# A change to a kernel

A Trainium2 kernel in Tile. Each change is traced through the code before it is run; then its result is given, and at the end why.

## The inputs

From the reference program:

~~~python
D_MODEL = 1024
BATCH = 1
SEQ = 256
DEPTH = 2
CHUNK = 64
N_A_LAYERS = DEPTH // 2
N_B_LAYERS = DEPTH - N_A_LAYERS
N_DENSE_FFN = (DEPTH + 1) // 2
N_MOE_FFN = DEPTH // 2
DEEPNORM_ALPHA = (2.0 * DEPTH) ** 0.25
DEEPNORM_BETA = (8.0 * DEPTH) ** -0.25
LN_EPS = 1e-5
RET_HEADS = 4
RET_QK_DIM = D_MODEL // RET_HEADS
RET_V_WIDTH = 2 * D_MODEL
RET_V_DIM = RET_V_WIDTH // RET_HEADS
RET_IN_WIDTH = 2 * D_MODEL + 2 * RET_V_WIDTH
ROPE_BASE = 10000.0
SB_HEADS = 16
SB_HEAD_DIM = D_MODEL // SB_HEADS
SB_QBLOCK = 128
D_FF = 2816
N_EXPERTS = 8
TOP_K = 2
D_EXPERT = 3584
D_MIX = D_MODEL
ATTN_WIDTH = D_MIX // 2
ATTN_HEAD_DIM = 64
ATTN_HEADS = ATTN_WIDTH // ATTN_HEAD_DIM
DILATED_PATTERNS = ((128, 1), (512, 4), (2048, 16))
ROPE_THETA = 10000.0
MLSTM_WIDTH = D_MIX - ATTN_WIDTH
MLSTM_HEADS = 4
MLSTM_HEAD_DIM = MLSTM_WIDTH // MLSTM_HEADS
MLSTM_CHUNK = 128
MLSTM_CONV = 5
PROJ_COLS = 3 * ATTN_WIDTH + 4 * MLSTM_WIDTH + 4 * MLSTM_HEADS
FFN_CONV = 3
def setup_inputs(seed=0):
    out = dict(first_inputs(seed))
    for name, value in second_inputs(seed + 1).items():
        if name != "x":
            out[name + "_2"] = value
    return out
def setup_inputs(seed=0):
    import zlib
    import numpy as np
    out = dict(_drawn_inputs(seed))
    spreads = {}
    factors = {'mlstm_conv_b_2': 2.986, 'mlstm_head_g_2': 2.669, 'ffn_post_g_2': 3.598}
    for name, (base, spread) in spreads.items():
        noise = np.random.default_rng([zlib.crc32(name.encode()), seed]).standard_normal(out[name].shape)
        drawn = base * np.exp(spread * noise) if base else spread * noise
        out[name] = __import__('jax').numpy.asarray(drawn.astype(out[name].dtype))
    for name, factor in factors.items():
        out[name] = (out[name] * factor).astype(out[name].dtype)
    return out
~~~

## The kernel

This version passes the check below. Parts that the changes do not touch are left out, as marked.

~~~python
import math
from contextlib import ExitStack
import numpy as np
import concourse.bass as bass
import concourse.tile as tile
from concourse import mybir
from concourse._compat import with_exitstack
F32 = mybir.dt.float32
F32R = mybir.dt.float32r
BF = mybir.dt.bfloat16
I32 = mybir.dt.int32
U32 = mybir.dt.uint32
AF = mybir.ActivationFunctionType
OP = mybir.AluOpType
PSUM = bass.MemoryType.PSUM
S, D = 256, 1024
KC = D // 128
ALPHA = 4.0 ** 0.25
LN_EPS = 1e-5
RMS_EPS = 1e-6
NEG = -1e30
RH = 4
FT = 22
# ... lines 24 to 29 stand in the diff
        self.pairs = pairs
        self.free = [(pool, "b%d" % i, len(units)) for i in range(count)]
        self.n_load = self.n_h = self.n_l = self.n_get = self.n_done = 0
        self.rt, self.ht, self.held = {}, {}, {}
    def widen(self, slots):
        self.free = slots + self.free
    def take(self, i, name, dt=F32R):
# ... lines 37 to 39 left out
        return s[0].tile([128, UNIT], dt, tag=s[1], name=name), s
    def spare(self, i):
        return sum(i < s[2] for s in self.free)
# ... lines 43 to 56 left out
    def split_h(self):
# ... lines 58 to 63 left out
        self.nc.scalar.activation(h, self.rt[i][0], AF.Copy)
# ... lines 65 to 93 left out
    def done(self):
        self.free += self.held.pop(self.n_done)
        self.n_done += 1
def bcast(ap, n):
    return bass.AP(tensor=ap.tensor, offset=ap.offset, ap=[[0, 128], [1, n]])
def tok(t):
    return slice(t * 128, t * 128 + 128)
def half(f):
    return slice(f * 512, f * 512 + 512)
class Net:
    PAIRS, BUFS = 5, 13
    def __init__(self, ctx, tc, a):
        self.ctx, self.tc, self.nc, self.a = ctx, tc, tc.nc, a
        def pool(name, bufs, **k):
            return ctx.enter_context(tc.tile_pool(name=name, bufs=bufs, **k))
        self.ring = pool("ring", 1)
        self.gl, self.xt, self.xT = pool("gl", 1), pool("xt", 1), pool("xT", 1)
        self.sm = pool("sm", 2)
        self.ps = pool("ps", 1, space=PSUM)
        ctx.enter_context(tc.manual_schedule())
    def prepare(self, units):
        self.W = Stream(self.nc, self.ring, self.PAIRS, self.BUFS, units)
    def psA(self):
        return self.ps.tile([128, 2, 512], F32, tag="A", name="pa", bufs=2)
    def psP(self, shape, dt=F32):
        return self.ps.tile(shape, dt, tag="P", name="pp", bufs=4)
    def small(self, n, tag):
        return self.sm.tile([128, n], F32, tag=tag, name=tag)
    def load(self, pool, ap, shape, name):
        t = pool.tile(shape, F32, tag=name, name=name)
        self.nc.gpsimd.dma_start(t, ap)
        return t
    def consts(self):
# ... lines 127 to 130 left out
        self.slot = self.load(gl, a["c_slot"], [128, 128], "slot")
# ... lines 132 to 135 left out
        wr = self.sm.tile([128, KC, E], F32, tag="z", name="wr")
        nc.gpsimd.dma_start(wr, a["moe_w_router"])
        self.wr = gl.tile([128, KC, 2 * E], F32R, name="wrs")
        nc.gpsimd.tensor_copy(self.wr[:, :, :E], wr)
        nc.gpsimd.tensor_tensor(self.wr[:, :, E:], wr, self.wr[:, :, :E].bitcast(F32), op=OP.subtract)
        self.fold = self.load(gl, a["c_fold"], [2 * E, E], "fold")
        self.rot2 = self.load(gl, a["c_rot2"], [128, 2, 2, 32], "rot2")
        self.eps_ln = gl.tile([128, 1], F32, name="eps_ln")
        nc.vector.memset(self.eps_ln, LN_EPS)
# ... lines 145 to 153 stand in the diff
    def mm3(self, out, pairs):
        n = len(pairs)
        for i, (w, x) in enumerate(pairs):
            self.nc.tensor.matmul(out, lhsT=w, rhs=x, start=(i == 0), stop=(i == n - 1))
    def get8(self):
        return [x.rearrange("p (k c) -> p k c", k=KC) for x in self.W.get()]
    def projA(self, between=None, apart=False):
        h, l = self.get8()
        ps = [self.psP([128, S]) for _ in range(2)] if apart else self.psP([128, 2, S])
        for c in range(2):
            if c and between:
                between(ps)
            s = tok(c)
            self.mm3(ps[c] if apart else ps[:, c, :], [p for k in range(KC) for p in (
# ... lines 168 to 173 stand in the diff
        self.mm3(ps[:, t, :], [p for k in range(KC) for p in (
            (self.xh[:, k, s], h[:, k, :]), (self.xh[:, k, s], l[:, k, :]), (self.xl[:, k, s], h[:, k, :]))])
    def projB(self):
        w = self.get8()
        ps = self.psP([128, 2, 256])
        for t in range(2):
            self.tokB(ps, w, t)
        self.W.done()
        return ps
    def out_unit(self, acc, w, yh, yl, u, t, first, last):
        h, l = (x.rearrange("p (k c) -> p k c", k=2) for x in w)
        s = tok(t)
        for kk in range(2):
            k = 2 * u + kk
            for i, (x, ww) in enumerate(((yh, h), (yh, l), (yl, h))):
                for f in range(2):
                    self.nc.tensor.matmul(acc[:, f, :], lhsT=x[:, k, s], rhs=ww[:, kk, half(f)],
                                          start=(first and kk == 0 and i == 0), stop=(last and kk == 1 and i == 2))
    def proj_out(self, yh, yl, n, joint):
        accs = [self.psA(), self.psA()]
        m = 4
        for u in range(n - m):
# ... lines 196 to 198 left out
            self.W.done()
            self.W.advance()
        self.tail(accs, [(yh, yl, u) for u in range(n - m, n)], n == m, joint)
    def tail(self, accs, items, first, joint, hooks=()):
        m = len(items)
        ws = [self.W.get() for _ in range(m)]
        for i, (yh, yl, u) in enumerate(items):
            if i < len(hooks):
                hooks[i]()
            self.out_unit(accs[0], ws[i], yh, yl, u, 0, first and i == 0, i == m - 1)
        self.W.advance()
        joint.stats(0, accs[0])
        accs[1] = accs[1] or self.psA()
        for i, (yh, yl, u) in enumerate(items):
            self.out_unit(accs[1], ws[i], yh, yl, u, 1, first and i == 0, i == m - 1)
            self.W.done()
# ... lines 215 to 220 left out
    def head(self, joint, table, n=4):
        ws, ps = [], []
        for i in range(n):
            if i == n - 1:
                joint.trans(1)
                self.nc.scalar.preload_act_table_set(table + "_and_others")
            ws.append(self.get8())
            ps.append(self.psP([128, 2, 256]))
            self.tokB(ps[i], ws[i], 0)
        self.W.advance()
        for i in range(n):
# ... lines 232 to 238 stand in the diff
            nc.scalar.activation(x, ps, AF.Copy)
            return x
        def flip(x):
            pt = self.psP([128, 2, S])
            for c in range(2):
                for t in range(2):
                    nc.tensor.transpose(pt[:, c, tok(t)], x[:, t, tok(c)], self.ident)
            return pt
        k = 0
        for ps in first:
            x = copied(ps)
            if last is not None:
                yield flip(last)
            last = x
            k += 1
        ps = self.projA()
# ... lines 255 to 261 stand in the diff
        r = self.small(n, tag)
        self.nc.vector.reciprocal(r, sd)
        return r
# ... lines 265 to 270 stand in the diff
        fh, fl = (x.rearrange("p k s -> p (k s)") for x in (self.xh, self.xl))
        for p in range(4):
            s = half(p)
            nc.sync.dma_start(xr[:, s], a["xT"][:, s])
            nc.sync.dma_start(t[:, s], W.units[0][:, s])
        for p in range(4):
            s = half(p)
            self.split(fh[:, s], fl[:, s], xr[:, s])
            self.split(h[:, s], l[:, s], t[:, s])
        W.ht[0] = (h, l)
        W.held[0] = [sh, sl]
        W.free += [sx, sw]
        W.n_load = W.n_h = W.n_l = 1
        W.fill()
# ... lines 285 to 297 stand in the diff
        nc, tc, a = self.nc, self.tc, self.a
        W = self.W
        with tc.tile_pool(name="r1", bufs=1) as p, tc.tile_pool(name="r2", bufs=2) as w:
            cs = self.load(p, a["c_rot1"], [128, 2, S], "cs")
            ds = p.tile([128, 2, RH, 384], F32, tag="ds", name="ds")
            dec, sc = ds[:, 0], ds[:, 1]
            nc.gpsimd.dma_start(dec, a["c_decay"])
            qk = p.tile([128, 2, RH, 2, S], F32, tag="b0", name="qk")
            v = p.tile([128, 2, 2 * D], F32, tag="b1", name="v")
            onT = p.tile([128, 16, S], F32, tag="b2", name="onT")
            def scores(h):
                ps = self.psP([128, 384])
                for i in range(2):
                    nc.tensor.matmul(ps[:, :256], lhsT=qk[:, 1, h, i, :128], rhs=qk[:, 0, h, i, :],
                                     start=(i == 0), stop=(i == 1))
                for i in range(2):
                    nc.tensor.matmul(ps[:, 256:], lhsT=qk[:, 1, h, i, 128:], rhs=qk[:, 0, h, i, 128:],
                                     start=(i == 0), stop=(i == 1))
                nc.vector.tensor_tensor(sc[:, h, :], ps, dec[:, h, :], op=OP.mult)
            on = {}
            def pv(h, t):
                ps = self.psP([128, 512])
                vs = half(h)
                if t == 0:
                    nc.tensor.matmul(ps, lhsT=sc[:, h, :128], rhs=v[:, 0, vs], start=True, stop=True)
                else:
                    nc.tensor.matmul(ps, lhsT=sc[:, h, 128:256], rhs=v[:, 0, vs], start=True, stop=False)
                    nc.tensor.matmul(ps, lhsT=sc[:, h, 256:], rhs=v[:, 1, vs], start=False, stop=True)
                st = self.sm.tile([128, 6], F32, tag="st1", name="st1")
                nc.vector.bn_stats(st, ps)
                mv = self.small(2, "mv")
                nc.vector.bn_aggr(mv, st)
                r = self.rstd(mv[:, 1:2], self.eps_ln, 1.0)
                on[h, t] = w.tile([128, 512], F32, tag="wk", name="on")
                nc.vector.tensor_scalar(on[h, t], ps, mv[:, 0:1], r, op0=OP.subtract, op1=OP.mult)
            def tr(h, t):
                o = on.pop((h, t))
                ps = self.psP([128, 4, 128])
                for j in range(4):
                    nc.tensor.transpose(ps[:, j, :], o[:, tok(j)], self.ident)
# ... lines 338 to 345 stand in the diff
            for h in range(RH):
                for u in range(2):
                    ps = self.projB()
                    c = h * 512 + u * 256
                    nc.scalar.activation(v[:, :, c:c + 256], ps, AF.Copy)
                    for f in todo:
                        f()
                    todo = []
                    if u == 0:
                        scores(h)
                        if h > 0:
                            pv(h - 1, 0)
                            todo = [lambda h=h: (pv(h - 1, 1), tr(h - 1, 0))]
                    elif h > 0:
                        todo = [lambda h=h: tr(h - 1, 1)]
                    W.advance()
            pv(3, 0)
# ... lines 363 to 375 stand in the diff
                W.advance()
            self.proj_out(yh, yl, 8, joint)
            return joint
    def ffn(self, joint0):
        nc, tc, W = self.nc, self.tc, self.W
        with tc.tile_pool(name="f1", bufs=1) as p, tc.tile_pool(name="f2", bufs=2) as w:
# ... lines 382 to 388 stand in the diff
                self.split(yh[:, j, :], yl[:, j, :], sg)
                W.advance()
            self.proj_out(yh, yl, FT // 2, joint)
            return joint
    def stick(self, joint0):
        nc, tc, a, W = self.nc, self.tc, self.a, self.W
        self.span = ExitStack()
        inner = ExitStack()
        o = self.shared = self.span.enter_context(tc.tile_pool(name="s0", bufs=1))
# ... lines 398 to 400 left out
        p = inner.enter_context(tc.tile_pool(name="s1", bufs=1))
        w = inner.enter_context(tc.tile_pool(name="s2", bufs=2))
# ... lines 403 to 412 left out
        def z(c):
            A = self.psA()
            za[c] = A
            for j in range(2):
                r = slice(64 * j, 64 * j + 64)
                nc.tensor.matmul(A[:, j, :256], lhsT=kT[r, c, :128], rhs=qT[r, c, :], start=True, stop=True)
                nc.tensor.matmul(A[:, j, 256:384], lhsT=kT[r, c, 128:], rhs=qT[r, c, 128:], start=False, stop=True,
                                 skip_group_check=True)
            e = w.tile([128, 2, 384], F32, tag="e", name="e")
            nc.scalar.activation(e, A[:, :, :384], AF.Abs)
            nc.scalar.activation(e, e, AF.Exp, scale=-1.0)
            nc.scalar.activation(e, e, AF.Ln, bias=1.0)
            nc.vector.scalar_tensor_tensor(e, A[:, :, :384], 0.0, e, op0=OP.max, op1=OP.add)
            d = e.rearrange("p j (b t) -> p j b t", b=3)[:, :, 0::2, :]
            nc.gpsimd.tensor_tensor(d, d, mask[:, None, None, :].to_broadcast([128, 2, 2, 128]), op=OP.mult)
            spt[c] = e, [w.tile([128, 2, 384], F32R, tag=x, name=x, bufs=1) for x in ("sh", "sl")]
# ... lines 429 to 432 left out
        def between(c):
            A, sp = za.pop(c), spt.pop(c)
            def mm(o, l, r):
                nc.tensor.matmul(o, lhsT=l, rhs=r, start=False, stop=True, skip_group_check=True)
            for j in range(2):
                mm(A[:, j, :128], self.identb, negb)
                mm(A[:, j, 256:384], self.identb, negb)
            for x in sp:
                for j in range(2):
                    mm(A[:, j, :256], triN, x[:, j, :256])
                    mm(A[:, j, 128:256], oneN, x[:, j, 256:])
                    mm(A[:, j, 256:384], triN, x[:, j, 256:])
            wt[c] = w.tile([128, 2, 384], F32, tag="w", name="w")
            nc.scalar.activation(wt[c], A[:, :, :384], AF.Exp)
        def pv(c):
            x = wt.pop(c)
            ps = self.psP([128, S])
            for j in range(2):
                r = slice(64 * j, 64 * j + 64)
                hd = slice(c * 128 + 64 * j, c * 128 + 64 * j + 64)
                nc.tensor.matmul(ps[r, :], lhsT=v[:, 0, hd], rhs=x[:, j, :256], start=True, stop=False,
                                 skip_group_check=True)
                nc.tensor.matmul(ps[r, 128:], lhsT=v[:, 1, hd], rhs=x[:, j, 256:], start=False, stop=True,
                                 skip_group_check=True)
            self.split(oh[:, c, :], ol[:, c, :], ps)
        first = self.head(joint0, "natural_log_exp")
        for u in range(3):
            nc.scalar.activation(v[:, :, u * 256:u * 256 + 256], next(first), AF.Copy)
            W.advance()
        kx = w.tile([128, 2, 384], F32, tag="w", name="kx")[:, :, :256]
        nc.scalar.activation(kx, next(first), AF.Copy)
        for u in range(1, 8):
            W.advance()
            i = u // 2
            def query(ps, c):
                nc.scalar.activation(qT[:, 2 * i + c, :], ps[c], AF.Copy, scale=0.125)
            def first_block(ps):
                if u == 1:
                    pk = self.psP([128, 2, S])
                    for c in range(2):
                        for t in range(2):
                            nc.tensor.transpose(pk[:, c, tok(t)], kx[:, t, tok(c)], self.ident)
                    nc.scalar.activation(kT[:, :2, :], pk, AF.Copy)
                query(ps, 0)
            if u % 2:
                query(self.projA(first_block, True), 1)
            else:
                nc.scalar.activation(kT[:, 2 * i:2 * i + 2, :], self.projA(), AF.Copy)
# ... lines 481 to 484 left out
            if c > 1:
                pv(c - 2)
            if c > 0:
                between(c - 1)
        W.advance()
        wv, ps = self.get8(), self.psP([128, 2, 256])
# ... lines 491 to 493 left out
        pv(5)
        self.tokB(ps, wv, 1)
        W.done()
        nc.scalar.activation(v[:, :, 768:], ps, AF.Copy)
        between(6)
        parts(7)
        joint = LayerNorm(self, o, w, 2, "kT")
        def last():
            pv(6)
            pv(7)
# ... lines 504 to 506 left out
        self.tail([self.psA(), None], [(oh, ol, u) for u in range(4)], True, joint,
                  [lambda: None, lambda: between(7), last])
        return joint
    def open_moe(self):
        W = self.W
        self.mp = p = self.span.enter_context(self.tc.tile_pool(name="m1", bufs=1))
        self.moe_i = i = W.n_get
        end = i + 6 * E * SL
        W.widen([(p, "yy", i + 44), (p, "acc", i + 46), (p, "more", end)])
        W.fill()
    def moe(self, joint0):
        nc, tc, a, W = self.nc, self.tc, self.a, self.W
        with self.span:
            p, o = self.mp, self.shared
            end = self.moe_i + 6 * E * SL
# ... lines 522 to 524 left out
            def wide(name):
                return o.tile([128, 2, D], F32R, tag=name, name="x3" + name)
            X3[0] = wide("oh"), wide("ol")
# ... lines 528 to 540 left out
            def logits(t):
                ps = self.psP([2 * E, 128])
                self.mm3(ps, [(self.wr[:, k, :], x[:, k, tok(t)]) for k in range(KC) for x in (self.xh, self.xl)])
                nc.scalar.activation(lt[:, t, :], ps, AF.Copy)
                ps = self.psP([128, E])
                nc.tensor.matmul(ps, lhsT=lt[:, t, :], rhs=self.fold, start=True, stop=True)
                nc.scalar.activation(lg[:, t, :], ps, AF.Copy)
            def route(t):
# ... lines 549 to 553 left out
                nc.vector.tensor_tensor(sel[:, t, :], s1[:, 0, t, :], s1[:, 1, t, :], op=OP.add)
            def high_part(t):
                nc.scalar.activation(X3[0][0][:, t, :], x[:, t, :], AF.Copy)
            def low_part(t):
                h, l = X3[0]
                nc.vector.tensor_tensor(l[:, t, :], x[:, t, :], h[:, t, :].bitcast(F32), op=OP.subtract)
            logits(0)
            high_part(0)
            joint0.trans(1)
            route(0)
# ... lines 564 to 570 stand in the diff
            nc.vector.tensor_tensor(pw[:, :, 0:1], top[:, :, 1:2], top[:, :, 0:1], op=OP.subtract)
            nc.scalar.preload_act_table_set("exp_and_others")
            nc.scalar.activation(pw[:, :, 0:1], pw[:, :, 0:1], AF.Exp)
            nc.scalar.preload_act_table_set("silu_and_others")
            ps = self.psP([128, 3, E])
            nc.tensor.matmul(ps[:, 0, :], lhsT=low, rhs=sel[:, 0, :], start=True, stop=True)
# ... lines 577 to 580 left out
            nc.vector.scalar_tensor_tensor(posm, ps[:, :2, :], 1.0, sel, op0=OP.add, op1=OP.mult)
            nc.vector.tensor_scalar(posm, posm, -1.0, None, op0=OP.add)
            def onehot(dst, e, base):
                for t in range(2):
                    if base:
                        nc.vector.tensor_scalar(dst[:, t], slot, float(base), posm[:, t, e:e + 1],
                                                op0=OP.add, op1=OP.is_equal)
                    else:
                        nc.vector.tensor_scalar(dst[:, t], slot, posm[:, t, e:e + 1], None, op0=OP.is_equal)
            PM, XG = {}, {}
            def onehots(pr):
                PM[pr] = p.tile([128, 2, 2, 128], F32R, tag="PM", name="PM", bufs=2)
# ... lines 593 to 598 left out
            def gather(dh, dl, src, n, kk, wide=False):
                A = self.psA() if wide else None
                qs = [A[:, i, :].rearrange("p (j c) -> p j c", j=2) if wide else self.psP([128, 2, n])
                      for i in range(2)]
                for x, q in zip(X3[0], qs):
                    for j in range(2):
                        k = 2 * kk + j
                        for t in range(2):
                            nc.tensor.matmul(q[:, j, :], lhsT=x[:, t, tok(k)], rhs=src(t),
                                             start=(t == 0), stop=(t == 1))
                nc.scalar.activation(dh[:, 2 * kk:2 * kk + 2, :], qs[0], AF.Copy)
                nc.vector.tensor_copy(dl[:, 2 * kk:2 * kk + 2, :], qs[1])
            def regather(new=True):
                if new:
                    X3[0] = wide("oh"), wide("ol")
# ... lines 614 to 616 left out
            def gather_step(pr, kk, wide=False):
                if kk == 0:
                    XG[pr] = self.new_xT() if pr % 2 else (
                        o.tile([128, KC, S], F32R, tag="kT", name="xgh"),
                        p.tile([128, KC, S], F32R, tag="xgl", name="xgl"))
                gather(XG[pr][0], XG[pr][1], lambda t: PM[pr][:, t], 256, kk, wide)
                if kk == 3:
                    n = (2 * pr + 1 if pr < 3 else E) * 6 * SL
                    W.widen([(o, t, self.moe_i + n + (26, 26, 8, -14)[pr]) for t in ("oh", "ol")])
            def gates():
                nc.vector.tensor_scalar(pw[:, :, 1:2], pw[:, :, 0:1], 1.0, None, op0=OP.add)
                nc.vector.reciprocal(pw[:, :, 2:3], pw[:, :, 1:2])
                nc.vector.tensor_tensor(pw[:, :, 3:4], pw[:, :, 0:1], pw[:, :, 2:3], op=OP.mult)
                for t in range(2):
                    nc.vector.tensor_scalar(gate[:, t, :], s1[:, 0, t, :], pw[:, t, 2:3], None, op0=OP.mult)
                    nc.vector.scalar_tensor_tensor(gate[:, t, :], s1[:, 1, t, :], pw[:, t, 3:4], gate[:, t, :],
                                                   op0=OP.mult, op1=OP.add)
            def slot_gate(dst, src, e):
# ... lines 635 to 638 left out
                nc.scalar.activation(dst, q, AF.Copy)
            def back(dst, src):
# ... lines 641 to 643 left out
                nc.scalar.activation(dst, q, AF.Copy)
            def mm_in(q, xh, xl, h, l, k0, nk=4):
                h = h.rearrange("p (k c) -> p k c", k=nk)
                l = l.rearrange("p (k c) -> p k c", k=nk)
                for kk in range(nk):
                    k = k0 + kk
                    for i, (x, ww) in enumerate(((xh, h), (xh, l), (xl, h))):
                        nc.tensor.matmul(q, lhsT=x[:, k, :], rhs=ww[:, kk, :], start=(k == 0 and i == 0),
                                         stop=(k == KC - 1 and i == 2))
            def mm_out(A, hh, hl, h, l, s, k0, nk=2):
                h = h.rearrange("p (k c) -> p k c", k=nk)
                l = l.rearrange("p (k c) -> p k c", k=nk)
                for kk in range(nk):
                    k = k0 + kk
                    for i, (x, ww) in enumerate(((hh, h), (hh, l), (hl, h))):
# ... lines 659 to 662 left out
            def act(g, u, y):
                nc.scalar.activation(y, g, AF.Silu)
                nc.vector.tensor_tensor(y, y, u, op=OP.mult)
# ... lines 666 to 668 left out
            def turn(y, hh, hl):
                q = self.psP([128, 4, 128])
                for j in range(4):
                    nc.tensor.transpose(q[:, j, :], y[:, tok(j)], self.ident)
                self.split(hh, hl, q)
            def scaled(A, sg):
                yy = p.tile([128, 2, D], F32R, tag="yy", name="yy")
                yh, yl = yy[:, 0, :], yy[:, 1, :]
                for q, s in A:
                    nc.scalar.activation(yh[:, s], q, AF.Copy, scale=sg)
                    nc.vector.scalar_tensor_tensor(yl[:, s], q, sg, yh[:, s].bitcast(F32),
                                                   op0=OP.mult, op1=OP.subtract)
                return yh, yl
            def sums(n):
                A = [self.psA() for _ in range(n)]
# ... lines 684 to 686 left out
            def combine(P, yh, yl, t, wide, first=False):
                q = self.psA() if wide else None
                for f in range(2):
                    r = q[:, f, :] if wide else self.psP([128, 512])
                    for i, y in enumerate((yh, yl)):
                        nc.tensor.matmul(r, lhsT=P[:, t, :], rhs=y[:, half(f)], start=(i == 0), stop=(i == 1))
                    if not wide:
                        o = acc[:, t, half(f)]
                        nc.vector.tensor_tensor(o, r, o, op=OP.add)
                if wide:
                    o, q = acc[:, t, :], q.rearrange("p f c -> p (f c)")
                    if first:
                        nc.vector.tensor_copy(o, q)
                    else:
                        nc.vector.tensor_tensor(o, q, o, op=OP.add)
            def overflow():
# ... lines 703 to 705 left out
                gh, gl = (ov_x[:, i * D:i * D + D].rearrange("p (k s) -> p k s", k=KC) for i in range(2))
                P2 = p.tile([128, 2, 2, 128], F32R, tag="PM", name="P2", bufs=2)[:, :, 0]
# ... lines 708 to 714 left out
                X3[0] = wide("oh"), wide("ol")
                with tc.If(most > 128):
                    regather(False)
                    for e in range(E):
                        onehot(P2, e, 128)
                        back(T2, P2)
                        sg = sgate[:, E + e:E + e + 1]
                        ov_r = p.tile([128, UNIT], F32, tag="yy", name="ov_r")[:, :D]
                        slot_gate(sg, P2, e)
# ... lines 724 to 735 left out
                        yh, yl = scaled(A[1], sg)
# ... lines 737 to 740 left out
            for st in [(e, s) for e in range(E) for s in range(SL)] + [None]:
                if st is not None:
# ... lines 743 to 748 left out
                    xh, xl = (t[:, :, tok(e % 2)] for t in XG[e // 2])
                    g = self.psP([128, 512])
                    for hf in range(2):
# ... lines 752 to 754 left out
                        mm_in(g, xh, xl, *W.get(), 4 * hf)
                        W.done()
# ... lines 757 to 773 left out
                if st is not None:
                    u = self.psP([128, 512])
                    for hf in range(2):
                        mm_in(u, xh, xl, *W.get(), 4 * hf)
                        W.done()
# ... lines 779 to 784 left out
                    if e == E - 1 and 2 <= s < 6:
                        c = (slice(None), s // 4, half(s % 2))
                        nc.gpsimd.tensor_scalar(x[c], x[c], ALPHA, None, op0=OP.mult)
                        nc.gpsimd.tensor_tensor(acc[c], acc[c], x[c], op=OP.add)
# ... lines 789 to 822 left out
    def hybrid(self, l, joint0):
        nc, tc, a, W = self.nc, self.tc, self.a, self.W
        with tc.tile_pool(name="h1", bufs=1) as p, tc.tile_pool(name="h2", bufs=2) as w:
# ... lines 826 to 836 left out
            cs = self.rot2
            gs = p.tile([128, 2, KC, 100], F32R, tag="at", name="gs")
            gh, gl = gs[:, 0], gs[:, 1]
            negm = p.tile([128, 2, 128], BF, name="negm")
            qk = p.tile([128, 2, 4, S], F32, tag="qk", name="qk")
# ... lines 842 to 845 left out
            sg = p.tile([128, 2, 512], F32, tag="sg", name="sg")
# ... lines 847 to 885 left out
            at = p.tile([128, 4, 2, S], F32, tag="at", name="at")
            dn = {}
            def rotated(ps):
                x = w.tile([128, 2, 4, 2, 32], F32, tag="cv", name="ro")
                t1, t2 = (w.tile([128, 2, 8, 32], F32, tag="wk", name=n) for n in ("t1", "t2"))
# ... lines 891 to 893 left out
                t1, t2 = (t.rearrange("p t (h i) d -> p t h i d", i=2) for t in (t1, t2))
# ... lines 895 to 906 left out
            def attend(n):
# ... lines 908 to 919 left out
                if n > 0:
                    nc.scalar.activation(at[:, 2 + (n - 1) % 2], A[:, 0, :].rearrange("p (t s) -> p t s", t=2), AF.Copy)
# ... lines 922 to 925 left out
                for t in range(2):
                    nc.vector.tensor_tensor_reduce(x[:, t, :], ps[:, t, :], bias[:, t, :], 1.0, -3e38, op0=OP.add,
                                                   op1=OP.max, accum_out=m[:, t:t + 1])
                nm = self.small(2, "nm")
                nc.vector.tensor_scalar(nm, m, -1.0, None, op0=OP.mult)
# ... lines 931 to 933 left out
            def normalise(n):
# ... lines 935 to 937 left out
                nc.vector.tensor_tensor(x, x, d[:, :, None].to_broadcast([128, 2, S]), op=OP.mult)
            def pv(c):
                ps = self.psP([128, S])
                for j in range(2):
                    hd = slice((2 * c + j) * 64, (2 * c + j) * 64 + 64)
                    for jt in range(2):
                        nc.tensor.matmul(ps[64 * j:64 * j + 64, :], lhsT=v[:, jt, hd], rhs=at[:, 2 + j, jt, :],
                                         start=(jt == 0), stop=(jt == 1), skip_group_check=True)
                self.split(ya[0][:, c, :], ya[1][:, c, :], ps)
            Dt = {}
            def gates(h):
                A = self.psA()
                f, b = h, 32 + h
                def row(r, c0, c1):
                    q = slice(0, 4) if r < 32 else slice(32, 36)
                    return negid[q, r:r + 1].to_broadcast([4, 128]), M[q, c0:c1]
                def mm(o, lr, start):
                    nc.tensor.matmul(o, lhsT=lr[0], rhs=lr[1], start=start, stop=True, skip_group_check=True)
# ... lines 956 to 966 left out
            def mscores(h):
                ps = self.psP([128, 2, S])
                for t in range(2):
                    nc.tensor.matmul(ps[:, t, :], lhsT=mqk[:, 4 + h, tok(t)], rhs=mqk[:, h, :], start=True, stop=True)
                x = Dt[h]
                k = 0.25 * 128.0 ** -0.5
                for i, c0, c1, t, s0 in ((0, 0, 256, 0, 0), (0, 256, 384, 1, 128), (1, 0, 128, 0, 0),
                                         (1, 128, 384, 1, 0)):
                    nc.vector.scalar_tensor_tensor(x[:, i, c0:c1], ps[:, t, s0:s0 + c1 - c0], k, x[:, i, c0:c1],
                                                   op0=OP.mult, op1=OP.mult)
            ssq = p.tile([128, 8], F32, name="ssq")
            def mout(h):
# ... lines 979 to 998 left out
                for t in range(2):
                    y = mix[:, t, tok(h)]
                    nc.vector.tensor_scalar(y, o(0, t)[:, :128], r[:, 0, t:t + 1], None, op0=OP.mult)
                    nc.vector.scalar_tensor_tensor(y, o(1, t)[:, :128], r[:, 1, t:t + 1], y, op0=OP.mult, op1=OP.add)
                    j = w.tile([128, 128], BF, tag="junk1", name="junk1")
                    nc.scalar.activation(j, y, AF.Square, accum_out=ssq[:, 2 * h + t:2 * h + t + 1])
            def conv(ps, i, u):
                y = w.tile([128, 2, S], F32, tag="cv", name="cv")
                ks = [cw[:, 4 * i + 2 * u + c, :] for c in range(2)]
                for c, k in enumerate(ks):
                    nc.scalar.activation(y[:, c, :], ps[:, c, :], AF.Identity, scale=k[:, 2:3], bias=k[:, 5:6])
                return ps, y, ks, mqk[:, 4 * i + 2 * u:4 * i + 2 * u + 2, :]
            def taps(ps, y, ks, dst):
                for j, (o, s) in ((0, (slice(2, S), slice(0, S - 2))), (1, (slice(1, S), slice(0, S - 1))),
                                  (3, (slice(0, S - 1), slice(1, S))), (4, (slice(0, S - 2), slice(2, S)))):
                    for c, k in enumerate(ks):
                        nc.vector.scalar_tensor_tensor(y[:, c, o], ps[:, c, s], k[:, j:j + 1], y[:, c, o],
                                                       op0=OP.mult, op1=OP.add)
                th = w.tile([128, 2, S], F32, tag="wk", name="th")
                nc.scalar.activation(th, y, AF.Tanh, scale=0.5)
                return dst, th, y
            def silu(dst, th, y):
                nc.vector.scalar_tensor_tensor(dst, th, 1.0, y, op0=OP.add, op1=OP.mult)
# ... lines 1022 to 1024 left out
            def mnorm():
                nc.scalar.preload_act_table_set("sqrt_and_others")
                nc.scalar.activation(rs, ssq, AF.Sqrt, scale=4.0 / 128, bias=eps4)
                nc.vector.reciprocal(rs, rs)
            def gated(i, ps):
                c = slice(256 * i, 256 * i + 256)
                nc.scalar.activation(sg[:, :, c], ps, AF.Tanh, scale=0.5)
                nc.vector.scalar_tensor_tensor(sg[:, :, c], sg[:, :, c], 1.0,
                                               hg[:, None, c].to_broadcast([128, 2, 256]), op0=OP.add, op1=OP.mult)
            def mfinal(i):
                for h in (2 * i, 2 * i + 1):
                    for t in range(2):
                        y = mix[:, t, tok(h)]
                        nc.vector.scalar_tensor_tensor(y, y, rs[:, 2 * h + t:2 * h + t + 1], sg[:, t, tok(h)],
                                                       op0=OP.mult, op1=OP.mult)
            first = self.head(joint0, "natural_log_exp")
# ... lines 1041 to 1044 left out
            for u in range(14):
                A = u in (5, 6, 9, 10)
                ps = next(first) if u < 4 else self.projA() if A else self.projB()
                if 0 < u < 5:
                    i = u - 1
                    flip([qk[:, i % 2, i // 2 * 2:i // 2 * 2 + 2]], aq.pop(i), 0, 1.0 if i % 2 else 0.125)
# ... lines 1051 to 1055 left out
                elif u in (4, 8):
                    i = u // 8
                    nc.scalar.activation(v[:, :, i * 256:i * 256 + 256], ps, AF.Copy)
                elif u in (7, 11):
                    i = u // 11
                    nc.scalar.activation(va[:, :, 2 * i:2 * i + 2, :128], ps.rearrange("p t (h d) -> p t h d", h=2),
                                         AF.Copy)
                else:
                    gated(u - 12, ps)
                if u in (7, 9, 11, 13):
                    pv((u - 7) // 2)
# ... lines 1067 to 1074 left out
                if A:
                    silu(*c)
# ... lines 1077 to 1087 left out
            ym = [p.tile([128, 4, S], F32R, tag=x, name="ym") for x in ("va", "qk")]
            def normed(i):
                flip([y[:, 2 * i:2 * i + 2, :] for y in ym], mix, 2 * i)
            self.tail([self.psA(), self.psA()], [(*ya, 0), (*ya, 1), (*ym, 0), (*ym, 1)], True, joint,
                      [lambda: mfinal(1), lambda: normed(0), lambda: normed(1)])
            return joint
    def conv_ffn(self, l, joint0):
        nc, tc, a, W = self.nc, self.tc, self.a, self.W
        with tc.tile_pool(name="c1", bufs=1) as p, tc.tile_pool(name="c2", bufs=2) as w:
            joint = RmsNorm(self, p, w, a["ffn_post_g"][l], a["mix_pre_g"][1] if l == 0 else None)
            cw = self.load(p, a["conv3"][l], [128, 2 * FT, 4], "cw")
            yh = p.tile([128, FT, S], F32R, name="yh")
            yl = p.tile([128, FT, S], F32R, name="yl")
            for j, ps in enumerate(self.features(self.head(joint0, "gelu_apprx_tanh"), FT, w)):
                u = w.tile([128, 2, S], F32, tag="u", name="u")
                for c in range(2):
                    k = cw[:, j + c * FT, :]
                    nc.scalar.activation(u[:, c, :], ps[:, c, :], AF.Identity, scale=k[:, 1:2], bias=k[:, 3:4])
                for c in range(2):
                    k = cw[:, j + c * FT, :]
                    nc.vector.scalar_tensor_tensor(u[:, c, 1:], ps[:, c, :S - 1], k[:, 0:1], u[:, c, 1:],
                                                   op0=OP.mult, op1=OP.add)
                    nc.vector.scalar_tensor_tensor(u[:, c, :S - 1], ps[:, c, 1:], k[:, 2:3], u[:, c, :S - 1],
                                                   op0=OP.mult, op1=OP.add)
                more = W.split_h()
                nc.scalar.activation(u[:, 0, :], u[:, 0, :], AF.Gelu_apprx_tanh)
                nc.vector.tensor_tensor(u[:, 0, :], u[:, 0, :], u[:, 1, :], op=OP.mult)
# ... lines 1115 to 1118 left out
            self.proj_out(yh, yl, FT // 2, joint)
            return joint
class Joint:
    early = (0, 1, 2)
    def __init__(self, net, p, w):
        self.n, self.nc, self.p, self.w = net, net.nc, p, w
    def gains(self, tag, *aps):
        t = self.p.tile([128, 2, D], F32, tag=tag, name="gains")
        for i, ap in enumerate(aps):
            self.nc.gpsimd.dma_start(t[:, i, :], bcast(ap, D))
        return t[:, 0, :], t[:, 1, :]
    def begin(self):
        n = self.n
        self.xo = self.xn = n.x
        self.nc.scalar.preload_act_table_set("sqrt_and_others")
        self.src = {}
    def trans(self, t):
# ... lines 1136 to 1141 stand in the diff
            for j in range(4):
                nc.tensor.transpose(q[:, j, :], src[:, tok(4 * f + j)], n.ident)
            k = slice(4 * f, 4 * f + 4)
            n.split(n.xh[:, k, tok(t)], n.xl[:, k, tok(t)], q)
    def flat(self, acc):
        return acc if len(acc.shape) == 2 else acc.rearrange("p a b -> p (a b)")
class LayerNorm(Joint):
    def __init__(self, net, p, w, i, tag="jg"):
        super().__init__(net, p, w)
        self.g, self.b = self.gains(tag, net.a["ln_g"][i], net.a["ln_b"][i])
    def norm(self, z, dst, t):
# ... lines 1153 to 1158 left out
        for f in range(2):
            s = half(f)
            nc.vector.scalar_tensor_tensor(z[:, s], z[:, s], mv[:, 0:1], self.g[:, s], op0=OP.subtract, op1=OP.mult)
            if f == 0:
                nc.vector.reciprocal(r, sd)
            nc.vector.scalar_tensor_tensor(dst[:, s], z[:, s], r, self.b[:, s], op0=OP.mult, op1=OP.add)
    def stats(self, t, acc):
# ... lines 1166 to 1171 left out
        for f in range(2):
            s = half(f)
            nc.vector.scalar_tensor_tensor(z[:, s], self.xo[:, t, s], ALPHA, acc[:, s], op0=OP.mult, op1=OP.add)
# ... lines 1175 to 1177 left out
class PreNorm:
    def pre(self, t):
# ... lines 1180 to 1182 left out
        junk = n.sm.tile([128, D], BF, tag="junk", name="junk", bufs=1)
        for f in range(2):
            nc.scalar.activation(junk[:, half(f)], x[:, half(f)], AF.Square, accum_out=ss[:, f:f + 1])
        nc.vector.tensor_tensor(ss[:, 2:3], ss[:, 0:1], ss[:, 1:2], op=OP.add)
        r = n.rstd(ss[:, 2:3], n.eps_rms, 1.0 / D)
        z = n.sm.tile([128, D], F32, tag="z", name="z")
        for f in range(2):
            s = half(f)
            nc.vector.scalar_tensor_tensor(z[:, s], x[:, s], r, self.g2[:, s], op0=OP.mult, op1=OP.mult)
        self.src[t] = z
class MoeNorm(LayerNorm, PreNorm):
    def __init__(self, net, p, w, i, pre):
        Joint.__init__(self, net, p, w)
        g = p.tile([128, 2, D], F32, tag="oh", name="jg")
        b = p.tile([128, 2, D], F32, tag="ol", name="jb")
        self.g, self.g2, self.b = g[:, 0, :], g[:, 1, :], b[:, 0, :]
        for t, ap in ((self.g, net.a["ln_g"][i]), (self.b, net.a["ln_b"][i]), (self.g2, net.a["mix_pre_g"][pre])):
            net.nc.gpsimd.dma_start(t, bcast(ap, D))
# ... lines 1201 to 1209 left out
class RmsNorm(Joint, PreNorm):
    def __init__(self, net, p, w, post, pre, tag="jg"):
        super().__init__(net, p, w)
        if pre is None:
            self.g, self.g2 = self.gains(tag, post)[0], None
        else:
            self.g, self.g2 = self.gains(tag, post, pre)
    def stats(self, t, acc):
# ... lines 1218 to 1223 left out
        junk = n.sm.tile([128, D], BF, tag="junk", name="junk", bufs=1)
        nc.scalar.activation(junk, acc, AF.Square, accum_out=ss)
        for f in range(2):
            nc.vector.tensor_tensor(z[:, half(f)], acc[:, half(f)], self.g[:, half(f)], op=OP.mult)
        r = n.rstd(ss, n.eps_rms, 1.0 / D)
        for f in range(2):
            s = half(f)
            nc.vector.scalar_tensor_tensor(self.xn[:, t, s], z[:, s], r, self.xo[:, t, s], op0=OP.mult, op1=OP.add)
            if self.g2 is None:
                nc.sync.dma_start(n.a["out"][tok(t), s], self.xn[:, t, s])
# ... lines 1234 to 1238 left out
def unit_list(a):
    def flat(ap):
        return [ap[i] for i in range(ap.shape[0])]
# ... lines 1242 to 1274 left out
def constants():
# ... lines 1276 to 1281 left out
    c["c_rot1"] = np.stack([np.cos(ang), np.sin(ang)], 1).astype(f)
    inv = (f(10000.0) ** (-np.arange(0, 64, 2, dtype=f) / f(64))).astype(f)
    ang = (np.arange(S, dtype=f)[:, None] * inv[None, :]).astype(f)
    c["c_rot2"] = np.stack([np.cos(ang), np.sin(ang)], 1).astype(f).reshape(2, 128, 2, 32).transpose(1, 0, 2, 3)
# ... lines 1286 to 1306 left out
def layout(i):
    con = np.ascontiguousarray
    def cols(w, order=None):
        n = w.shape[1] // 128
        w = w.reshape(KC, 128, n, 128)
        if order is not None:
            w = w[:, :, order]
        return con(w.reshape(KC, 128, n // 2, 256).transpose(2, 1, 0, 3)).reshape(n // 2, 128, UNIT)
    def rows(w):
        return con(w.reshape(-1, 2, 128, D).transpose(0, 2, 1, 3)).reshape(-1, 128, UNIT)
    inter = np.arange(2 * FT).reshape(2, FT).T.reshape(-1)
# ... lines 1318 to 1320 left out
    o["xT"] = con(x.reshape(S, KC, 128).transpose(2, 1, 0)).reshape(128, UNIT)
# ... lines 1322 to 1328 left out
    o["moe_w_router"] = con(i["moe_w_router"][0].reshape(KC, 128, E).transpose(1, 0, 2))
    w = i["moe_w_in"][0].reshape(E, 2, 4, 128, 2, SL, 512)
    o["moe_w_in"] = con(w.transpose(0, 5, 4, 1, 3, 2, 6)).reshape(E, SL, 2, 2, 128, UNIT)
    w = i["moe_w_out"][0].reshape(E, SL, 2, 2, 128, D)
    o["moe_w_out"] = con(w.transpose(0, 1, 2, 4, 3, 5)).reshape(E, SL, 2, 128, UNIT)
# ... lines 1334 to 1343 left out
    o["w_gate"] = np.zeros((2, 128, KC, 100), wi.dtype)
    o["w_gate"][..., rows_] = wi[:, :, 3584:].reshape(2, KC, 128, 16).transpose(0, 2, 1, 3)
# ... lines 1346 to 1353 left out
    o["conv3"] = con(c3.reshape(2, 4, 2 * FT, 128).transpose(0, 3, 2, 1))
# ... lines 1355 to 1370 left out
~~~

## The check

Each version is built for the chip and then run in the instruction-level simulator with its race detector on. The run must end, and the outputs must be finite and agree with the reference within bounds. A version can fail by a data race, a semaphore race, a deadlock, NaN or inf, wrong values, a read of memory that it has not written, or a refusal by the build. The simulator fills memory that was never written with NaN and refuses most reads of bytes that still belong to an earlier tile. Tile gives a tile its slot at its first write; tiles of one tag take their slots in the order in which the code first writes them, while other ready work may be reordered; a deadlock over slots is found when the kernel is built.

## Change 1, to the kernel above

~~~diff
--- before.py
+++ after.py
@@ -24,6 +24,11 @@
 E = 8
 SL = 7
 UNIT = 2048
+class Lent:
+    def __init__(self, ap):
+        self.ap = ap
+    def tile(self, shape, dt, tag, name):
+        return self.ap if dt == F32 else self.ap.bitcast(dt)
 class Stream:
     def __init__(self, nc, pool, pairs, count, units):
         self.nc, self.units = nc, units
@@ -145,9 +150,8 @@
         self.eps_rms = gl.tile([128, 1], F32, name="eps_rms")
         nc.vector.memset(self.eps_rms, RMS_EPS)
     def new_xT(self):
-        xh = self.xT.tile([128, KC, S], F32R, tag="xh", name="xh")
-        xl = self.xT.tile([128, KC, S], F32R, tag="xl", name="xl")
-        return xh, xl
+        self.xx = x = self.xT.tile([128, 2, KC, S], F32R, tag="x", name="xx")
+        return x[:, 0], x[:, 1]
     def split(self, h, l, src, eng=None):
         self.nc.scalar.activation(h, src, AF.Copy)
         (eng or self.nc.vector).tensor_tensor(l, src, h.bitcast(F32), op=OP.subtract)
@@ -168,6 +172,21 @@
                 (h[:, k, s], self.xh[:, k, :]), (h[:, k, s], self.xl[:, k, :]), (l[:, k, s], self.xh[:, k, :]))])
         self.W.done()
         return ps
+    def projW(self, pool, tag):
+        h, l = self.get8()
+        A = self.psA()
+        x = pool.tile([128, 2, S], F32, tag=tag, name="sum", bufs=2)
+        for c in range(2):
+            s, o = tok(c), A[:, c, :].rearrange("p (j s) -> p j s", j=2)
+            for k in range(KC):
+                self.nc.tensor.matmul(o, lhsT=h[:, k, s], rhs=self.xp[:, :, k, :], start=(k == 0),
+                                      stop=(k == KC - 1))
+                self.nc.tensor.matmul(o[:, 0, :], lhsT=l[:, k, s], rhs=self.xh[:, k, :], start=False,
+                                      stop=(k == KC - 1), skip_group_check=True)
+            self.nc.scalar.activation(x[:, c, :], o[:, 1, :], AF.Copy)
+            self.nc.vector.tensor_tensor(x[:, c, :], o[:, 0, :], x[:, c, :], op=OP.add)
+        self.W.done()
+        return x
     def tokB(self, ps, w, t):
         h, l = w
         s = tok(t)
@@ -232,7 +251,7 @@
             self.tokB(ps[i], ws[i], 1)
             self.W.done()
             yield ps[i]
-    def features(self, first, n, pool):
+    def features(self, first, n, pool, wide=False):
         nc, last = self.nc, None
         def copied(ps):
             x = pool.tile([128, 2, 256], F32, tag="fl", name="fl", bufs=2)
@@ -255,7 +274,7 @@
         yield flip(last)
         yield ps
         for _ in range(n - k - 1):
-            yield self.projA()
+            yield self.projW(pool, "fl") if wide else self.projA()
     def rstd(self, var, eps, scale, n=1, tag="rs"):
         sd = self.small(n, tag + "_sd")
         self.nc.scalar.activation(sd, var, AF.Sqrt, bias=eps, scale=scale)
@@ -265,6 +284,7 @@
     def start(self):
         nc, a = self.nc, self.a
         self.xh, self.xl = self.new_xT()
+        self.xp = self.xx
         W = self.W
         (xr, sx), (t, sw) = W.take(0, "xr", F32), W.take(0, "raw", F32)
         (h, sh), (l, sl) = W.take(0, "wh"), W.take(0, "wl")
@@ -285,13 +305,12 @@
         W.advance()
         self.x = self.xt.tile([128, 2, D], F32, name="x")
         nc.sync.dma_start(self.x, a["x"])
-    def rotary(self, ps, out, cos, sin, scale, pool):
+    def rotary(self, ps, out, cos, sin, pool, own):
         nc = self.nc
-        t1 = pool.tile([128, 2, S], F32, tag="wk", name="t1", bufs=2)
+        t1 = pool.tile([128, 2, S], F32, tag="wk", name="t1", bufs=2) if own else ps
         t2 = pool.tile([128, 2, S], F32, tag="wk", name="t2", bufs=2)
-        for t, cs in ((t1, cos), (t2, sin)):
-            nc.vector.scalar_tensor_tensor(t, ps, scale, cs[:, None, :].to_broadcast([128, 2, S]),
-                                           op0=OP.mult, op1=OP.mult)
+        for t, cs in ((t2, sin), (t1, cos)):
+            nc.vector.tensor_tensor(t, ps, cs[:, None, :].to_broadcast([128, 2, S]), op=OP.mult)
         nc.gpsimd.tensor_tensor(out[:, 0, :], t1[:, 0, :], t2[:, 1, :], op=OP.subtract)
         nc.gpsimd.tensor_tensor(out[:, 1, :], t2[:, 0, :], t1[:, 1, :], op=OP.add)
     def retention(self):
@@ -338,8 +357,9 @@
                 nc.scalar.activation(onT[:, 4 * h:4 * h + 4, tok(t)], ps, AF.Copy)
             for i in range(2):
                 for h in range(RH):
-                    ps = self.projA()
-                    self.rotary(ps, qk[:, i, h], cs[:, 0, :], cs[:, 1, :], 1.0, w)
+                    first = i == h == 0
+                    ps = self.projA() if first else self.projW(w, "wk")
+                    self.rotary(ps, qk[:, i, h], cs[:, 0, :], cs[:, 1, :], w, first)
                     W.advance()
             nc.scalar.preload_act_table_set("sqrt_and_others")
             todo = []
@@ -363,13 +383,16 @@
             yh = p.tile([128, 16, S], F32R, tag="b0", name="yh")
             yl = p.tile([128, 16, S], F32R, tag="b1", name="yl")
             for j in range(8):
-                ps = self.projA(lambda ps: (tr(2, 1), pv(3, 1)) if j == 0 else None)
                 if j < 2:
+                    ps = self.projA(lambda ps: (tr(2, 1), pv(3, 1)) if j == 0 else None)
                     tr(3, j)
                 if j == 0:
                     nc.scalar.preload_act_table_set("silu_and_others")
                     joint = LayerNorm(self, p, w, 0, "ds")
-                sg = w.tile([128, 2, S], F32, tag="wk", name="sg")
+                if j < 2:
+                    sg = w.tile([128, 2, S], F32, tag="wk", name="sg")
+                else:
+                    sg = ps = self.projW(w, "wk")
                 nc.scalar.activation(sg, ps, AF.Silu)
                 nc.vector.tensor_tensor(sg, sg, onT[:, 2 * j:2 * j + 2, :], op=OP.mult)
                 self.split(yh[:, 2 * j:2 * j + 2, :], yl[:, 2 * j:2 * j + 2, :], sg)
@@ -382,7 +405,7 @@
             joint = LayerNorm(self, p, w, 1)
             yh = p.tile([128, FT, S], F32R, name="yh")
             yl = p.tile([128, FT, S], F32R, name="yl")
-            for j, ps in enumerate(self.features(self.head(joint0, "silu"), FT, w)):
+            for j, ps in enumerate(self.features(self.head(joint0, "silu"), FT, w, True)):
                 sg = w.tile([128, S], F32, tag="sg", name="sg")
                 nc.scalar.activation(sg, ps[:, 0, :], AF.Silu)
                 nc.vector.tensor_tensor(sg, sg, ps[:, 1, :], op=OP.mult)
@@ -564,7 +587,8 @@
             low_part(0)
             logits(1)
             high_part(1)
-            W.widen([(self.xT, x, self.moe_i + 70) for x in ("xh", "xl")])
+            lent = self.xT.tile([128, 2, UNIT], F32, tag="x", name="lent")
+            W.widen([(Lent(lent[:, i, :]), None, self.moe_i + 70) for i in range(2)])
             W.pairs = 3
             W.fill()
             route(1)
@@ -1136,6 +1160,7 @@
         n, nc = self.n, self.nc
         if t == 0:
             n.xh, n.xl = n.new_xT()
+            n.xp = n.xx
         src = self.src[t]
         for f in range(2):
             q = n.psA()[:, 0, :].rearrange("p (b c) -> p b c", b=4) if t else n.psP([128, 4, 128])
~~~

### Trace

1. Hunks in order:
- `Lent`: a stand-in pool whose `tile` returns a fixed AP, bitcast when the dtype is not F32.
- `new_xT`: one tile `[128, 2, KC, S]`, tag `x`, replaces tags `xh` and `xl` in the one-buffer pool `xT`. It also sets `self.xx`.
- `projW`: new projection using one `psA` tile (two banks) and an SBUF tile `sum`.
- `features`: a `wide` flag selects `projW(pool, "fl")`.
- `start` and `trans` set `xp`.
- `rotary`: the scale is dropped, the order is sin then cos, and t1 may be `ps` itself.
- `retention`: seven of eight q/k projections and gates j = 2..7 use `projW` with tag `wk`.
- `ffn` passes `True`.
- `moe`: a tile `lent` with tag `x`, two halves given to `W.widen` with limit `moe_i + 70`.

2. `projW` shapes. `h` is `[128, 8, 256]` and `h[:, k, s]` is 128x128. `self.xp[:, :, k, :]` is `[128, 2, 256]` with a middle step of 8*256 = 2048 elements inside one partition row of 4096, so 512 moving columns. `o` is `A[:, c, :]` seen as `[128, 2, 256]`, 512 fp32, exactly one 2 KiB bank. The Trainium skill's PSUM page limits one matmul to one bank and 512 columns, and this meets it. All later steps stay inside the row.

3. Does the accumulation give the three products? For c = 0, k = 0: `start=True` clears the bits of bank 0 and writes h·xh into `o[:, 0]` and h·xl into `o[:, 1]`. The `l` matmul has `start=False` and lands on columns whose bits are now set, so it adds l·xh. At k = 4 both add. At k = 7 the first has `stop=True`, and the second adds once more with `skip_group_check=True`; `last_mm` has no effect on hardware. `o[:, 0]` = (h+l)·xh and `o[:, 1]` = h·xl. Their sum is the same three products as `projA`. For c = 1 the other bank is used, so its `start` clears nothing of bank 0. The group checker sees one start and one stop on unskipped matmuls over the whole bank, which is a well-formed group.

4. Evacuation. ACT writes `x[:, c, :]` from `o[:, 1, :]`, then DVE does `tensor_tensor(x[:, c, :], o[:, 0, :], x[:, c, :])`. Could ACT and DVE meet in one bank? DVE reads the `x` that ACT writes, so it starts after ACT is complete. PE meanwhile writes the other bank. DVE has one PSUM and one SBUF input, which the PSUM page allows. The output is SBUF fp32, so nothing narrow is written to PSUM. The column order `x[:, c, :]` is that of `ps[:, c, :]`.

5. PSUM slots. Tag `A` has two buffers of two banks; tag `P` four. In retention the first use of `A` is now `projW`. Each A tile's last reader is the DVE add of the same call. Gate j = 7 ends before `proj_out` asks for two A tiles, which wait only for earlier adds. In `ffn`, `joint.trans(1)` uses `psA` inside `head` and is drained by `split` before the first wide unit. No A tile waits on a later instruction.

6. Tag `wk`, two slots, q/k phase. Trip 0 (own): t2 is written, then t1, though `tile()` was called t1 first; the slot goes at first write and the code order is consistent. GpSimd reads both, freeing both. Trip 1: `sum` takes one slot, t2 the other. DVE computes t2 = ps·sin before overwriting ps with ps·cos, so the reversed tuple preserves the source. The in-place write has identical ranges, so a two-input elementwise op is safe. `out[:, 0] = t1[0] - t2[1]` and `out[:, 1] = t2[0] + t1[1]` are unchanged, and the removed scale was 1.0. The last trip (i = 1, h = 3) is the same. Then `on` tiles take over.

7. Tag `wk` at the gates. Before j = 0, `on(2,1)` and `on(3,0)` are live. In `between`, `tr(2,1)` frees one and `pv(3,1)` fills it; `tr(3,0)` frees the other for `sg` of j = 0. At j = 1, `tr(3,1)` frees the slot for that `sg`. At j = 2, `projW` waits for `split` of j = 0, already issued. `tr(3, j)` still precedes the read of `onT`. Silu runs in place on `sg`. No cycle.

8. Tag `fl` in `ffn`: both kinds of tile are `[128, 2, 256]` fp32, two buffers. `flip(last)` is issued before the first `sum`. The consumer reads `ps[:, 0, :]` and `ps[:, 1, :]` before the next request. With at most two tiles live, slots suffice. `conv_ffn` passes no flag and keeps `projA`.

9. Is `xp` ever stale? `start` sets it beside `xh`; `trans(0)` sets it just after `new_xT`. `gather_step` overwrites `self.xx` but not `xp`, and no printed MoE line reads `xp`. In `ffn` the halves t = 0 and t = 1 are both written (t = 1 inside `head`) before the first `projW`. So the wide read covers only written bytes.

10. The merged tile: the first write of a new `x` waits on readers of both halves. At `trans(0)` and at `gather_step(1, 0)` both halves were replaced together before, and their old readers stand earlier in the code. `rearrange("p k s -> p (k s)")` on `x[:, 0]` is contiguous. Size is 2*8*256*4 = 16384 bytes, as the two old tiles.

11. `lent`: `[128, 2, 2048]` fp32 is also 16384 bytes. Its first write comes from `W.fill()`, after `logits(1)`, the last printed reader of the old pair. Repeated units in one half lose the per-unit tile, so what orders a new DMA behind old reads? The tile's access history does: the overlapping bytes of one tile give WAR and RAW edges. The keyword call `tile([128, UNIT], dt, tag=s[1], name=name)` matches `Lent.tile`. The limit 70 is as before; unit 82 opens expert 2, whose `new_xT` must follow the last use, and that deadline is unmoved. Lines 37 to 39 that choose a slot are left out.

12. Does the F32 tile viewed as F32R make an illegal operand? Any h and l parts there would be written through the F32R view by ACT and the subtraction, then read through the same view; the sizes are equal. Whether the builder objects to raw F32 DMA bytes in the same tile is not settled by a page: the Trainium skill does not say. This is the residual risk.

13. Weighing: slots, banks, accumulation and names close. The riskiest new access is the reuse of `lent` halves, closed by the single tile's tracked accesses and the unchanged `self.moe_i + 70`. The expectation is that the version passes.

Verdict before the run: it passes the check (chance of passing: 82 in 100).

### Result

The version passed the check. It also gave the right result on a Trainium2 chip.

## Why change 1 passed

A near version deadlocked:

~~~text
DeadlockException: Deadlock detected!
Tile raw_281 (needed by I-282, InstDMACopy from kernel.py::56) is waiting for a slot of tag 'b9' of pool 'ring' (bufs=1); all of that tag's slots are held by raw_114.
Tile t2_272 (needed by I-274, InstTensorScalarPtr from kernel.py::314) is waiting for a slot of tag 'wk' of pool 'r2' (bufs=2); all of that tag's slots are held by sum_234, t1_271.
If the tiles on a line above must be live at the same time, raise bufs= for their tag or give some of them another tag.
  line 1390, in kernel: with tile.TileContext(nc) as tc:
~~~

From that version to this one (the hunks that bear on the fault; 2 others are left out):

~~~diff
--- before.py
+++ after.py
@@ -307,11 +306,10 @@
         self.x = self.xt.tile([128, 2, D], F32, name="x")
         nc.sync.dma_start(self.x, a["x"])
-    def rotary(self, ps, out, cos, sin, scale, pool):
+    def rotary(self, ps, out, cos, sin, pool, own):
         nc = self.nc
-        t1 = pool.tile([128, 2, S], F32, tag="wk", name="t1", bufs=2)
+        t1 = pool.tile([128, 2, S], F32, tag="wk", name="t1", bufs=2) if own else ps
         t2 = pool.tile([128, 2, S], F32, tag="wk", name="t2", bufs=2)
-        for t, cs in ((t1, cos), (t2, sin)):
-            nc.vector.scalar_tensor_tensor(t, ps, scale, cs[:, None, :].to_broadcast([128, 2, S]),
-                                           op0=OP.mult, op1=OP.mult)
+        for t, cs in ((t2, sin), (t1, cos)):
+            nc.vector.tensor_tensor(t, ps, cs[:, None, :].to_broadcast([128, 2, S]), op=OP.mult)
         nc.gpsimd.tensor_tensor(out[:, 0, :], t1[:, 0, :], t2[:, 1, :], op=OP.subtract)
         nc.gpsimd.tensor_tensor(out[:, 1, :], t2[:, 0, :], t1[:, 1, :], op=OP.add)
@@ -360,6 +358,7 @@
             for i in range(2):
                 for h in range(RH):
-                    ps = self.projA() if i == h == 0 else self.projW(w, "wk")
-                    self.rotary(ps, qk[:, i, h], cs[:, 0, :], cs[:, 1, :], 1.0, w)
+                    first = i == h == 0
+                    ps = self.projA() if first else self.projW(w, "wk")
+                    self.rotary(ps, qk[:, i, h], cs[:, 0, :], cs[:, 1, :], w, first)
                     W.advance()
             nc.scalar.preload_act_table_set("sqrt_and_others")
~~~

The tightest place is tag `wk` of pool `r2`, with `bufs=2`. From the second q/k trip on, `projW(w, "wk")` already holds one slot with `sum` when `rotary` begins. This version takes only one more: `t1 = ... if own else ps` makes t1 the `sum` tile itself. The order `((t2, sin), (t1, cos))` writes ps·sin to t2 before ps·cos overwrites ps, so both products read the intact projection. `first` keeps two real tiles for trip 0, where `projA` leaves ps in PSUM and no `sum` exists.

The near version ran `rotary` with separate t1 and t2 while `sum` lived in the same tag: three live tiles, two slots. Its message says exactly this: `t2_272` waits and `sum_234, t1_271` hold `wk`. The blocked t2 instruction is also the last reader of `sum`, and t1 is freed only after GpSimd reads it together with t2, so neither slot can be freed. The line about `raw_281` and tag `b9` is likely the weight stream stalled behind this.

The rule, from the message and the tile rules in the check: tiles live together in one tag may not outnumber its slots.

The trace in hindsight. The forecast was right. Step 6 decided it: it counts `sum` plus t2 in two `wk` slots, the count on which the near version deadlocked, and finds that sin precedes the in-place cos. The last step instead ranked the `lent` halves as riskiest; the message points to `wk`.



Recounted: 512 columns fill one bank, 2*8*256*4 gives 16384 bytes, and on(2,1) and on(3,0) are the tiles live before gate 0.

Step 11 rested in part on the left-out slot-choosing lines, and step 12 left the F32 to F32R view open. The pass shows only that neither stopped this version in the check, and the correct chip result supports the values.

To carry over. When a projection result moves from PSUM into an SBUF tile that shares a tag with its consumer's temporaries, count the tiles live at once against `bufs`. If a temporary is folded into the source, check that every other read of the source comes before the overwrite.
